# A change to a kernel

A Trainium2 kernel in Tile. Each change is traced through the code before it is run; then its result is given, and at the end why.

## The inputs

From the reference program:

~~~python
D_MODEL = 1024
BATCH = 1
SEQ = 512
DEPTH = 2
DEC_BATCH = 1
DEC_SEQ = 512
PAST_LEN = 128
ATT_HEADS = 8
ATT_KV_HEADS = 2
ATT_GROUP = ATT_HEADS // ATT_KV_HEADS
ATT_HEAD_DIM = 64
WINDOW = 128
ATT_BLOCK = 128
ROPE_THETA = 500000.0
ROPE_DIM = ATT_HEAD_DIM // 4
HG_HEADS = 8
HG_KEY_DIM = 64
HG_VAL_DIM = 64
HG_CHUNK = 64
D_FF = 4 * D_MODEL
ALPHA = (2 * DEPTH) ** 0.25
BETA = (8 * DEPTH) ** -0.25
LN_EPS = 1e-5
RMS_EPS = 1e-6
ATT_Q = ATT_HEADS * ATT_HEAD_DIM
ATT_KV = ATT_KV_HEADS * ATT_HEAD_DIM
HG_K = HG_HEADS * HG_KEY_DIM
HG_V = HG_HEADS * HG_VAL_DIM
SPLIT_SIZES = (ATT_Q, ATT_KV, ATT_KV, HG_K, HG_K, HG_K, HG_V, HG_V, D_MODEL, D_MODEL)
D_IN = sum(SPLIT_SIZES)
kernel_name = 'hybrid_gated_swa_hgrn2_encoder'
_drawn_inputs = setup_inputs
def setup_inputs(seed: int = 0) -> dict:
    key = jax.random.key(seed)
    ks = jax.random.split(key, 16)
    n = jax.random.normal
    f32 = jnp.float32
    return {
        'x_prompt': n(ks[0], (BATCH, SEQ, D_MODEL), f32),
        'x_sample': n(ks[1], (DEC_BATCH, DEC_SEQ, D_MODEL), f32),
        'w_in': n(ks[2], (DEPTH, D_MODEL, D_IN), f32) * D_MODEL ** -0.5,
        'att_sink': n(ks[3], (DEPTH, ATT_HEADS), f32) * 0.5,
        'hgrn_lb': n(ks[4], (DEPTH, 2, HG_K), f32) * 0.5,
        'hgrn_norm_g': 1.0 + 0.02 * n(ks[5], (DEPTH, HG_VAL_DIM), f32),
        'w_proj_att': n(ks[6], (DEPTH, ATT_Q, D_MODEL), f32) * ATT_Q ** -0.5,
        'w_proj_hgrn': n(ks[7], (DEPTH, HG_V, D_MODEL), f32) * HG_V ** -0.5,
        'w_out': n(ks[8], (DEPTH, D_MODEL, D_MODEL), f32) * (D_MODEL ** -0.5 * BETA),
        'ln1_g': 1.0 + 0.02 * n(ks[9], (DEPTH, D_MODEL), f32),
        'ln1_b': 0.02 * n(ks[10], (DEPTH, D_MODEL), f32),
        'w_ff1': n(ks[11], (DEPTH, D_MODEL, D_FF), f32) * D_MODEL ** -0.5,
        'w_ff2': n(ks[12], (DEPTH, D_FF, D_MODEL), f32) * (D_FF ** -0.5 * BETA),
        'ln2_g': 1.0 + 0.02 * n(ks[13], (DEPTH, D_MODEL), f32),
        'ln2_b': 0.02 * n(ks[14], (DEPTH, D_MODEL), f32),
    }
def setup_inputs(seed=0):
    import zlib
    import numpy as np
    out = dict(_drawn_inputs(seed))
    spreads = {}
    factors = {'att_sink': 8.0, 'hgrn_lb': 6.963, 'hgrn_norm_g': 8.0}
    for name, (base, spread) in spreads.items():
        noise = np.random.default_rng([zlib.crc32(name.encode()), seed]).standard_normal(out[name].shape)
        drawn = base * np.exp(spread * noise) if base else spread * noise
        out[name] = __import__('jax').numpy.asarray(drawn.astype(out[name].dtype))
    for name, factor in factors.items():
        out[name] = (out[name] * factor).astype(out[name].dtype)
    return out
~~~

## The kernel

This version passes the check below. Parts that the changes do not touch are left out, as marked.

~~~python
from contextlib import ExitStack
import numpy as np
import concourse.bass as bass
import concourse.tile as tile
from concourse import mybir
from concourse._compat import with_exitstack
F32 = mybir.dt.float32
F32R = mybir.dt.float32r
U8 = mybir.dt.uint8
AF = mybir.ActivationFunctionType
ALU = mybir.AluOpType
AX = mybir.AxisListType
PSUM = bass.MemoryType.PSUM
DEPTH = 2
D = 1024
SEQ = 512
NG = 2
P = 128
KT = D // P
DFF = 4 * D
ALPHA = (2 * DEPTH) ** 0.25
LN_EPS = 1e-5
RMS_EPS = 1e-6
NEG = -1.0e30
ROPE_THETA = 500000.0
ROPE_DIM = 16
C_AQ, C_AK, C_AV = 0, 512, 640
C_HQ, C_FF, C_FB, C_HI, C_HG = 768, 1280, 1792, 2304, 2816
C_GA, C_GB = 3328, 4352
K_COS, K_SIN, K_MASK, K_ID, K_ONE, K_END = 0, 512, 1024, 1408, 1536, 1664
LEVELS = (1, 2, 4, 8, 16, 32, 64)
MASKED = LEVELS[:-1]
M_ID = 2 * len(MASKED) * 32
M_END = M_ID + 64
def shape_constants():
    half = ROPE_DIM // 2
    inv = np.power(
        np.float32(ROPE_THETA),
        -np.arange(0, ROPE_DIM, 2, dtype=np.float32) / np.float32(ROPE_DIM),
    ).astype(np.float32)
    ang = np.arange(SEQ, dtype=np.float32)[None, :] * inv[:, None]
    c = np.zeros((P, K_END), np.float32)
    m = np.zeros((P, M_END), np.float32)
    c[:, K_COS:K_COS + SEQ] = 1.0
    for r in range(P):
        d = r % 64
        if d < ROPE_DIM:
            c[r, K_COS:K_COS + SEQ] = np.cos(ang[d % half])
            c[r, K_SIN:K_SIN + SEQ] = np.sin(ang[d % half]) * (-1.0 if d < half else 1.0)
    q = np.arange(P)[:, None]
    j = np.arange(P)[None, :]
    c[:, K_MASK:K_MASK + P] = np.where(j >= q, 0.0, NEG)
    c[:, K_MASK + 2 * P:K_MASK + 3 * P] = np.where(j <= q, 0.0, NEG)
    c[:, K_ID:K_ID + P] = np.eye(P, dtype=np.float32)
    c[:, K_ONE:K_ONE + P] = np.where(q // 64 == j // 64, 1.0 / 64.0, 0.0)
    s = np.arange(P)[:, None]
    i = np.arange(32)[None, :]
    for d in range(2):
        for n, h in enumerate(MASKED):
            o = (d * len(MASKED) + n) * 32
            same = (s % 64) // (2 * h) == i // h
            m[:, o:o + 32] = same & ((s % (2 * h)) // h == d)
    m[:, M_ID:] = s % 64 == np.arange(64)[None, :]
    return c, m
@with_exitstack
def tile_encoder_trunk(
    ctx: ExitStack,
    tc: tile.TileContext,
    x_prompt, x_sample, w_in, att_sink, hgrn_lb, hgrn_norm_g, w_proj_att, w_proj_hgrn,
    w_out, ln1_g, ln1_b, w_ff1, w_ff2, ln2_g, ln2_b, cst, msk,
    y_prompt, y_sample,
):
    nc = tc.nc
    glob = ctx.enter_context(tc.tile_pool(name="glob", bufs=1))
    psum = ctx.enter_context(tc.tile_pool(name="psum", bufs=4, space=PSUM))
    dram = ctx.enter_context(tc.tile_pool(name="dram", bufs=1, space=bass.MemoryType.DRAM))
    xin = [x_prompt[0], x_sample[0]]
    yout = [y_prompt[0], y_sample[0]]
    x_res = dram.tile([NG * SEQ, D], F32, name="x_res")
    o_sp = [dram.tile([8, P, NG * SEQ], F32, name=f"o_sp{l}") for l in range(DEPTH)]
    gates = [dram.tile([2, KT, P, NG * SEQ], F32, name=f"gates{l}") for l in range(DEPTH)]
    def mm_ps():
        return psum.tile([P, 512], F32, tag="mm", name="mm")
    def sm_ps():
        return psum.tile([P, 512], F32, tag="sm", name="sm")
    def raw_tile():
        return glob.tile([P, 1024], F32, tag="raw", name="raw", bufs=3)
    def w_tile():
        return glob.tile([P, 2, 1024], F32R, tag="w", name="w", bufs=3)
    def slots(pool):
        return lambda: pool.tile([P, 2048], F32R, tag="X", name="X", bufs=8)
    ident = glob.tile([P, P], F32, name="ident")
    nc.scalar.dma_start(ident, cst[:, K_ID:K_ID + P])
    def split(hi, lo, src, eng=None):
        nc.scalar.copy(hi, src)
        (eng or nc.gpsimd).tensor_tensor(lo, src, hi.bitcast(F32), op=ALU.subtract)
    def load_w(srcs):
        raw = raw_tile()
        rv = raw.rearrange("p (k n) -> p k n", n=P)
        k = 0
        for s in srcs:
            n = s.shape[0] // P
            nc.sync.dma_start(rv[:, k:k + n, :], s.rearrange("(k p) n -> p k n", p=P))
            k += n
        w = w_tile()
        split(w[:, 0, :k * P], w[:, 1, :k * P], raw[:, :k * P])
        return w.rearrange("p a (k n) -> p a k n", n=P)
    def mm3(ps, steps):
        n = len(steps)
        for i, (ah, al, bh, bl) in enumerate(steps):
            nc.tensor.matmul(ps, ah, bh, start=(i == 0), stop=False)
            nc.tensor.matmul(ps, ah, bl, start=False, stop=False)
            nc.tensor.matmul(ps, al, bh, start=False, stop=(i == n - 1))
    class Fm:
        def __init__(self, alloc):
            self.t = {
                (g, q, a): alloc().rearrange("p (k t) -> p k t", t=SEQ)
                for g in range(NG) for q in range(2) for a in range(2)
            }
        def at(self, g, k, a):
            return self.t[g, k // 4, a][:, k % 4, :]
        def put(self, j, nat):
            g, t0 = divmod(j * P, SEQ)
            for q in range(2):
# ... lines 125 to 134 left out
                )
    def project(w, x, g, ks=range(KT)):
        ps = mm_ps()
        mm3(ps, [(w[:, 0, i], w[:, 1, i], x.at(g, k, 0), x.at(g, k, 1)) for i, k in enumerate(ks)])
        return ps
    def layer_norm(y, gb, st):
        s6 = st.tile([P, 2, nc.vector.BN_STATS_DIM], F32, tag="s6", name="s6", bufs=2)
        for n in range(2):
            nc.vector.bn_stats(s6[:, n], y[:, n * 512:(n + 1) * 512])
        mv = st.tile([P, nc.vector.BN_AGGR_DIM], F32, tag="mv", name="mv", bufs=2)
        nc.vector.bn_aggr(mv, s6)
        rs = st.tile([P, 1], F32, tag="rs", name="rs", bufs=2)
        nc.vector.tensor_scalar(rs, mv[:, 1:2], LN_EPS, None, op0=ALU.add)
        nc.scalar.activation(out=rs, in_=rs, func=AF.Sqrt)
        nc.vector.reciprocal(rs, rs)
        for n in range(2):
            h = slice(n * 512, (n + 1) * 512)
            nc.vector.scalar_tensor_tensor(
                y[:, h], y[:, h], mv[:, 0:1], gb[0][n], op0=ALU.subtract, op1=ALU.mult
            )
            nc.vector.scalar_tensor_tensor(
                y[:, h], y[:, h], rs, gb[1][n], op0=ALU.mult, op1=ALU.add
            )
    def gate_maker(l, x, pool):
        todo = [(w, m) for w in range(2) for m in range(KT)]
        def gate(n=1):
            for _ in range(n):
                if not todo:
                    return
                which, m = todo.pop(0)
                c0 = (C_GA, C_GB)[which] + m * P
                w = load_w([w_in[l][:, c0:c0 + P]])
                for g in range(NG):
                    gt = pool.tile([P, SEQ], F32, tag="gt", name="gt", bufs=2)
                    nc.scalar.activation(out=gt, in_=project(w, x, g), func=AF.Sigmoid)
                    nc.sync.dma_start(gates[l][which, m][:, g * SEQ:(g + 1) * SEQ], gt)
                    yield
        return gate
    def hgrn(l, x, gate):
        with tc.tile_pool(name=f"hg{l}", bufs=1) as hp:
            mk = hp.tile([P, M_END], U8, name="mk")
            mk_raw = raw_tile()
            nc.sync.dma_start(mk_raw[:, :M_END], msk)
            nc.vector.tensor_copy(mk, mk_raw[:, :M_END])
            ones = hp.tile([P, P], F32, name="ones")
            nc.sync.dma_start(ones, cst[:, K_ONE:K_ONE + P])
            bd = [[hp.tile([P, 2, 256], F32, name=f"bd{g}{d}") for d in range(2)] for g in range(NG)]
            bd0 = hp.tile([P, 2, SEQ], F32, name="bd0")
            at = [hp.tile([P, 4, 2, P], F32, name=f"at{g}") for g in range(NG)]
            st = [hp.tile([P, 2, 3, P], F32, name=f"st{g}") for g in range(NG)]
            for t in bd[0] + bd[1] + [bd0] + at + st:
                nc.gpsimd.memset(t, 0.0)
            def t2k():
                return hp.tile([P, SEQ], F32, tag="t2k", name="t2k", bufs=8)
            def prep(p, u):
                for col in (C_FF, C_FB, C_HQ, C_HI, C_HG):
                    if l == 0 and p == 0 and col == C_FF:
                        w = w_first
                    else:
                        w = load_w([w_in[l][:, col + p * P:col + (p + 1) * P]])
                    for g in range(NG):
                        ps = project(w, x, g)
                        r = u[g]
                        if col in (C_FF, C_FB):
                            d = int(col == C_FB)
                            f = t2k()
                            nc.scalar.activation(out=f, in_=ps, func=AF.Sigmoid)
                            if l:
                                nc.gpsimd.tensor_scalar(
                                    f, f, oml[:, d, p:p + 1], lb[:, d, p:p + 1], op0=ALU.mult, op1=ALU.add
                                )
                            k = hp.tile([P, SEQ], F32, tag="K", name="K", bufs=8)
                            nc.gpsimd.tensor_scalar(k, f, -1.0, 1.0, op0=ALU.mult, op1=ALU.add)
                            r["f", d], r["k", d] = f, k
                        elif col == C_HQ:
                            sg = t2k()
                            nc.scalar.activation(out=sg, in_=ps, func=AF.Sigmoid)
                            q = t2k()
                            nc.vector.scalar_tensor_tensor(
                                q, ps, 0.125, sg, op0=ALU.mult, op1=ALU.mult
                            )
                            for d in range(2):
                                qd = hp.tile([P, SEQ], F32, tag="Q", name="Q", bufs=8)
                                nc.vector.tensor_tensor(qd, q, r["f", d], op=ALU.mult)
                                r["q", d] = qd
                            r["q0"] = q
                        elif col == C_HI:
                            vt = t2k()
                            nc.scalar.copy(vt, ps)
                            ps = sm_ps()
                            for c in range(4):
                                s = slice(c * P, (c + 1) * P)
                                nc.tensor.transpose(ps[:, s], vt[:, s], ident)
                            v = hp.tile([P, 4, P], F32, tag="V", name="V", bufs=3)
                            nc.scalar.copy(v, ps)
                            r["v"] = v
                        else:
                            sg = t2k()
                            nc.scalar.activation(out=sg, in_=ps, func=AF.Sigmoid)
                            hg = hp.tile([P, SEQ], F32, tag="hg", name="hg", bufs=3)
                            nc.vector.tensor_tensor(hg, ps, sg, op=ALU.mult)
                            r["hg"] = hg
                        yield
            def diagonal(g, r):
                kd = hp.tile([P, SEQ], F32, tag="kd", name="kd", bufs=1)
                nc.vector.tensor_tensor(kd, r["k", 0], r["k", 1], op=ALU.add)
                q = r["q0"]
                for h in range(2):
                    hs = slice(64 * h, 64 * h + 64)
                    nc.scalar.copy(bd0[hs, h, :], q[hs, :])
                pd = sm_ps()
                for c in range(4):
                    for i in range(2):
                        t = slice(c * P + 64 * i, c * P + 64 * i + 64)
                        nc.tensor.matmul(
                            pd[64 * i:64 * i + 64, c * P:(c + 1) * P].rearrange("p (e t) -> p e t", e=2),
                            kd[:, t], bd0[:, :, t], start=True, stop=True,
                        )
                for i in range(2):
                    hs = slice(64 * i, 64 * i + 64)
                    nc.vector.copy_predicated(
                        at[g][hs, :, :, hs].rearrange("p c e t -> p (c e) t"),
                        mk[hs, M_ID:M_ID + 64].unsqueeze(1).to_broadcast([64, 8, 64]),
                        pd[hs].rearrange("p (c t) -> p c t", t=64),
                    )
            def pick(g, d, r, h):
                rq = 1 - d
                qv = r["q", d].rearrange("p (n two h) -> p n two h", two=2, h=h)
                for e in range(2):
                    hs = slice(64 * e, 64 * e + 64)
                    src = qv[hs, :, rq, :]
                    dst = bd[g][d][hs, e, :].rearrange("p (n h) -> p n h", h=h)
                    if e:
                        nc.vector.tensor_copy(dst, src)
                    else:
                        nc.scalar.copy(dst, src)
            def grow(d, r, h):
                nb = SEQ // (2 * h)
                rq, rk = 1 - d, d
                qv = r["q", d].rearrange("p (n two h) -> p n two h", two=2, h=h)
                kv = r["k", d].rearrange("p (n two h) -> p n two h", two=2, h=h)
                tv = r["f", d].rearrange("p (n two) -> p n two", two=2)
                bc = [P, nb, h]
                nc.vector.tensor_tensor(
                    qv[:, :, rq, :], qv[:, :, rq, :],
                    tv[:, :, rk].unsqueeze(2).to_broadcast(bc), op=ALU.mult,
                )
                nc.vector.tensor_tensor(
                    kv[:, :, rk, :], kv[:, :, rk, :],
                    tv[:, :, rq].unsqueeze(2).to_broadcast(bc), op=ALU.mult,
                )
                nt = hp.tile([P, nb], F32, tag=f"tot{h}", name="tot", bufs=4)
                nc.vector.tensor_tensor(nt, tv[:, :, 0], tv[:, :, 1], op=ALU.mult)
                r["f", d] = nt
            def near(g, d, r, n, h):
                rq = 1 - d
                k, b = r["k", d], bd[g][d]
                ps = sm_ps()
                for c in range(4):
                    for i in range(2):
                        nc.tensor.matmul(
                            ps[64 * i:64 * i + 64, c * 64:(c + 1) * 64].rearrange("p (e t) -> p e t", e=2),
                            k[:, c * P + 64 * i:c * P + 64 * i + 64],
                            b[:, :, c * 64 + 32 * i:c * 64 + 32 * i + 32], start=True, stop=True,
                        )
                o = (d * len(MASKED) + n) * 32
                for i in range(2):
                    hs = slice(64 * i, 64 * i + 64)
                    nc.vector.copy_predicated(
                        at[g][hs, :, :, hs].rearrange(
                            "p c e (n two h) -> p (c e) n two h", two=2, h=h)[:, :, :, rq, :],
                        mk[hs, o:o + 32].rearrange("p (n h) -> p n h", h=h).unsqueeze(1)
                        .to_broadcast([64, 8, 32 // h, h]),
                        ps[hs, :256].rearrange("p (c n h) -> p c n h", c=8, h=h),
                    )
            def far(g, r):
                ps = sm_ps()
                for c in range(4):
                    for d in range(2):
                        hs = slice(64 * d, 64 * d + 64)
                        nc.tensor.matmul(
                            ps[hs, c * P:(c + 1) * P].rearrange("p (e t) -> p e t", e=2),
                            r["k", d][:, c * P + 64 * d:c * P + 64 * d + 64],
                            bd[g][d][:, :, c * 64:(c + 1) * 64], start=True, stop=True,
                        )
                for d in range(2):
                    hs = slice(64 * d, 64 * d + 64)
                    nc.scalar.copy(
                        at[g][hs, :, :, 64 - 64 * d:128 - 64 * d].rearrange("p c e t -> p (c e) t"),
                        ps[hs].rearrange("p (c t) -> p c t", t=64),
                    )
            def states(g, d, r):
                S, v = st[g], r["v"]
                cs = (0, 1, 2) if d == 0 else (3, 2, 1)
                ps = sm_ps()
                for i, c in enumerate(cs):
                    nc.tensor.transpose(
                        ps[:, i * P:(i + 1) * P], r["k", d][:, c * P:(c + 1) * P], ident
                    )
                kn = hp.tile([P, 3, P], F32, tag="kn", name="kn", bufs=2)
                nc.scalar.copy(kn, ps[:, :3 * P])
                ps = sm_ps()
                for i, c in enumerate(cs):
                    nc.tensor.matmul(
                        ps[:, i * P:(i + 1) * P], kn[:, i], v[:, c], start=True, stop=True
                    )
                for i, c in enumerate(cs):
                    for e in range(2):
                        hs = slice(64 * e, 64 * e + 64)
                        dst = S[hs, d, i, hs]
                        src = ps[hs, i * P + 64 * e:i * P + 64 * e + 64]
                        if i == 0:
                            nc.vector.tensor_copy(dst, src)
                        else:
                            nc.vector.scalar_tensor_tensor(
                                dst, S[hs, d, i - 1, hs], r["f", d][hs, c:c + 1], src,
                                op0=ALU.mult, op1=ALU.add,
                            )
            def finish(p, g, r):
                A, S, v = at[g], st[g], r["v"]
                po = sm_ps()
                for c in range(4):
                    s = slice(c * P, (c + 1) * P)
                    for e in range(2):
                        hs = slice(64 * e, 64 * e + 64)
                        nc.tensor.matmul(po[hs, s], v[:, c, hs], A[:, c, e], start=True, stop=False)
                    if c > 0:
                        nc.tensor.matmul(po[:, s], S[:, 0, c - 1], r["q", 0][:, s], start=False, stop=(c == 3))
                    if c < 3:
                        nc.tensor.matmul(po[:, s], S[:, 1, 2 - c], r["q", 1][:, s], start=False, stop=True)
                sq = t2k()
                nc.scalar.activation(out=sq, in_=po, func=AF.Square)
                pm = sm_ps()
                nc.tensor.matmul(pm, ones, sq, start=True, stop=True)
                rstd = t2k()
                nc.scalar.activation(out=rstd, in_=pm, func=AF.Ln, bias=RMS_EPS)
                nc.scalar.activation(out=rstd, in_=rstd, func=AF.Exp, scale=-0.5)
                o = t2k()
                nc.vector.scalar_tensor_tensor(
                    o, po, normg[:, l:l + 1], rstd, op0=ALU.mult, op1=ALU.mult
                )
                nc.vector.tensor_tensor(o, o, r["hg"], op=ALU.mult)
                nc.sync.dma_start(o_sp[l][4 + p][:, g * SEQ:(g + 1) * SEQ], o)
            def units(p, u):
                for g in range(NG):
                    diagonal(g, u[g])
                yield
                for n, h in enumerate(LEVELS):
                    for d in range(2):
                        for g in range(NG):
                            pick(g, d, u[g], h)
                            if h < 64:
                                near(g, d, u[g], n, h)
                                grow(d, u[g], h)
                    if h == 64:
                        for g in range(NG):
                            far(g, u[g])
                            for d in range(2):
                                grow(d, u[g], h)
                    yield
                for g in range(NG):
                    for d in range(2):
                        states(g, d, u[g])
                yield
                for g in range(NG):
                    finish(p, g, u[g])
                yield
            def blank():
                return [dict() for _ in range(NG)]
            u = blank()
            for _ in prep(0, u):
# ... lines 406 to 410 left out
    def weave(main, fill):
        for _ in main:
            next(fill, None)
        for _ in fill:
            pass
    def attention(l, x, gate):
        with tc.tile_pool(name=f"at{l}", bufs=1) as ap:
            tab = ap.tile([P, K_ID], F32, name="tab")
# ... lines 419 to 421 left out
            part = [ap.tile([P, SEQ], F32, name=f"part{i}") for i in range(2)]
# ... lines 423 to 425 left out
            def t2k():
                return ap.tile([P, SEQ], F32, tag="t2k", name="t2k", bufs=4)
            def rope_dup(ps, scale):
# ... lines 429 to 439 left out
                for e in range(2):
                    hs, os = slice(64 * e, 64 * e + 64), slice(64 - 64 * e, 128 - 64 * e)
                    z = ap.tile([P, SEQ], F32, tag="dup", name="dup", bufs=6)
# ... lines 443 to 447 left out
            def prep_k():
                w = load_w([w_in[l][:, C_AK:C_AK + P]])
                for g in range(NG):
                    for e, z in enumerate(rope_dup(project(w, x, g), 1.0)):
                        for a in range(2):
                            kst[g, e, a] = ap.tile([P, SEQ], F32R, name=f"kst{g}{e}{a}")
                        nc.scalar.copy(kst[g, e, 0], z)
                        nc.vector.tensor_tensor(
                            kst[g, e, 1], z, kst[g, e, 0].bitcast(F32), op=ALU.subtract
                        )
            def prep_v():
                w = load_w([w_in[l][:, C_AV:C_AV + P]])
                for g in range(NG):
                    vt = t2k()
                    nc.scalar.copy(vt, project(w, x, g))
                    ps = sm_ps()
                    for c in range(4):
                        s = slice(c * P, (c + 1) * P)
                        nc.tensor.transpose(ps[:, s], vt[:, s], ident)
                    vn[g] = ap.tile([P, 4, P], F32, name=f"vn{g}")
                    nc.scalar.copy(vn[g], ps)
            def prep_q(p):
                w = load_w([w_in[l][:, C_AQ + p * P:C_AQ + (p + 1) * P]])
                for g in range(NG):
                    qst[p, g] = []
                    for e, z in enumerate(rope_dup(project(w, x, g), 0.125)):
                        t = ap.tile([P, SEQ], F32R, tag="qs", name="qs", bufs=8)
                        nc.scalar.copy(t, z)
                        os = slice(64 - 64 * e, 128 - 64 * e)
                        nc.vector.tensor_tensor(t[os], z[os], t[os].bitcast(F32), op=ALU.subtract)
                        qst[p, g].append(t)
            def span(b):
                k0, k1 = max(b - 1, 0), min(b + 2, 4)
                return k0, k1, (k1 - k0) * P
            def scores(p, g):
                kv, qs = p // 2, qst[p, g]
                m = ap.tile([P, 3, 8], F32, tag="m", name="m", bufs=2)
                den = ap.tile([P, 2, 8], F32, tag="den", name="den", bufs=2)
                sc = {}
                for e in range(2):
                    h = l * 8 + 2 * p + e
                    for b in range(4):
# ... lines 490 to 497 left out
                        s = ap.tile([P, 3 * P], F32, tag="s", name="s", bufs=16)
# ... lines 499 to 521 left out
            def values(p, g, sc, den):
                kv = p // 2
                po = sm_ps()
                for b in range(4):
                    k0, k1, n = span(b)
                    pts = []
                    for e in range(2):
# ... lines 529 to 538 left out
                        pt = ap.tile([P, 3 * P], F32, tag="pt", name="pt", bufs=4)
# ... lines 540 to 548 left out
                o = ap.tile([P, SEQ], F32, tag="o", name="o", bufs=2)
# ... lines 550 to 568 left out
    xpool = tc.tile_pool(name="X0", bufs=1)
    a_tile = slots(xpool.__enter__())
    xT = Fm(a_tile)
    with tc.tile_pool(name="x0", bufs=1) as x0:
        xs = []
        for j in range(8):
            if j == 4:
                w_first = load_w([w_in[0][:, C_FF:C_FF + P]])
            t = x0.tile([P, D], F32, name=f"x0{j}")
# ... lines 578 to 582 left out
    sink = glob.tile([P, DEPTH * 8], F32, name="sink")
# ... lines 584 to 586 left out
    normg = glob.tile([P, DEPTH], F32, name="normg")
    for h in range(2):
        nc.sync.dma_start(normg[64 * h:64 * h + 64, :], hgrn_norm_g.rearrange("l e -> e l"))
    lbraw = glob.tile([P, DEPTH, 2, 4], F32, name="lbraw")
# ... lines 591 to 593 left out
    lb = glob.tile([P, 2, 4], F32, name="lb")
    oml = glob.tile([P, 2, 4], F32, name="oml")
    lmx = glob.tile([P, 2, 4], F32, name="lmx")
    lex = glob.tile([P, 2, 2, 4], F32, name="lex")
# ... lines 598 to 605 left out
    def x_rows(l, j):
        g, r = divmod(j, 4)
        if l == 0:
            return xin[g][r * P:(r + 1) * P, :]
        return x_res[j * P:(j + 1) * P, :]
    for l in range(DEPTH):
        last = l == DEPTH - 1
        with tc.tile_pool(name=f"gt{l}", bufs=1) as gpool:
# ... lines 614 to 626 left out
        xnext = tc.tile_pool(name=f"X{l + 1}", bufs=1, side=("right", "left")[l % 2])
        c_tile = slots(xnext.__enter__())
        with tc.tile_pool(name=f"ff{l}", bufs=1) as fp:
            def acc_tile():
                return fp.tile([P, D], F32, tag="acc", name="acc", bufs=8)
            def t512():
                return fp.tile([P, 512], F32, tag="t512", name="t512", bufs=5)
            mx = Fm(c_tile)
            branch = []
            for which, wp, ks in ((1, w_proj_hgrn, range(4, 8)), (0, w_proj_att, range(4))):
                for m_ in range(KT):
# ... lines 638 to 643 left out
                    for g in range(NG):
# ... lines 645 to 656 left out
                        nc.vector.tensor_tensor(mx.at(g, m_, 1), b, hi.bitcast(F32), op=ALU.subtract)
            def load_rows(src, eng=None, early=False):
                raw = raw_tile()
                nc.sync.dma_start(raw, src)
                t = w_tile() if early else a_tile().rearrange("p (a n) -> p a n", a=2)
                split(t[:, 0], t[:, 1], raw, eng)
                return t
            def load_ln(gain, bias):
                gb = []
                for v in (gain, bias):
                    hs = []
                    for n in range(2):
                        t = t512()
                        nc.sync.dma_start(
                            t, v[l, n * 512:(n + 1) * 512].unsqueeze(0).to_broadcast([P, 512])
                        )
                        hs.append(t)
                    gb.append(hs)
                return gb
            wo = [load_rows(w_out[l][k * P:(k + 1) * P, :], (nc.vector, nc.gpsimd)[k % 2], k < 2) for k in range(KT)]
            gb = load_ln(ln1_g, ln1_b)
            acc = []
            x1 = Fm(c_tile)
            for j in range(8):
                y = acc_tile()
                nc.sync.dma_start(y, x_rows(l, j))
                g, r = divmod(j, 4)
                ts = slice(r * P, (r + 1) * P)
                for n in range(2):
                    h = slice(n * 512, (n + 1) * 512)
                    ps = mm_ps()
                    mm3(ps, [
                        (mx.at(g, k, 0)[:, ts], mx.at(g, k, 1)[:, ts], wo[k][:, 0, h], wo[k][:, 1, h])
                        for k in range(KT)
                    ])
                    nc.vector.scalar_tensor_tensor(
                        y[:, h], y[:, h], ALPHA, ps, op0=ALU.mult, op1=ALU.add
# ... lines 694 to 698 left out
            def ff1(f):
                w = load_w([w_ff1[l][:, f * P:(f + 1) * P]])
                hd = a_tile().rearrange("p (a g t) -> p a g t", a=2, g=NG)
                for g in range(NG):
                    ps = project(w, x1, g)
                    t = t512()
# ... lines 705 to 711 left out
            def ff2(j, fs, hid, w2, first):
                g, r = divmod(j, 4)
                ts = slice(r * P, (r + 1) * P)
                for n in range(2):
# ... lines 716 to 724 left out
                    )
            def load_w2(f, eng=None, early=False):
                return load_rows(w_ff2[l][f * P:(f + 1) * P, :], eng, early)
            NF = DFF // P
# ... lines 729 to 762 left out
_INS = ['x_prompt', 'x_sample', 'w_in', 'att_sink', 'hgrn_lb', 'hgrn_norm_g', 'w_proj_att',
        'w_proj_hgrn', 'w_out', 'ln1_g', 'ln1_b', 'w_ff1', 'w_ff2', 'ln2_g', 'ln2_b']
_OUTS = [((1, 512, 1024), 'float32'), ((1, 512, 1024), 'float32')]
def kernel(**inputs):
# ... lines 767 to 775 left out
    for name, a in named:
        arrays[f"in_{name}_dram"] = a
        args.append(nc.dram_tensor(f"in_{name}_dram", a.shape, _mybir.dt.from_np(a.dtype), kind="ExternalInput").ap())
    for i, (shape, dtype) in enumerate(_OUTS):
        dt = _mybir.dt.from_np(_np.dtype(dtype))
        args.append(nc.dram_tensor(f"out_{i}_dram", shape, dt, kind="ExternalOutput").ap())
# ... lines 782 to 787 left out
~~~

## The check

Each version is built for the chip and then run in the instruction-level simulator with its race detector on. The run must end, and the outputs must be finite and agree with the reference within bounds. A version can fail by a data race, a semaphore race, a deadlock, NaN or inf, wrong values, a read of memory that it has not written, or a refusal by the build. The simulator fills memory that was never written with NaN and refuses most reads of bytes that still belong to an earlier tile. Tile gives a tile its slot at its first write; tiles of one tag take their slots in the order in which the code first writes them, while other ready work may be reordered; a deadlock over slots is found when the kernel is built.

## Change 1, to the kernel above

~~~diff
--- before.py
+++ after.py
@@ -29,9 +29,8 @@
 C_GA, C_GB = 3328, 4352
 K_COS, K_SIN, K_MASK, K_ID, K_ONE, K_END = 0, 512, 1024, 1408, 1536, 1664
 LEVELS = (1, 2, 4, 8, 16, 32, 64)
-MASKED = LEVELS[:-1]
-M_ID = 2 * len(MASKED) * 32
-M_END = M_ID + 64
+SHORT = LEVELS[:5]
+M_END = (1 + len(SHORT)) * 32
 def shape_constants():
     half = ROPE_DIM // 2
     inv = np.power(
@@ -54,13 +53,11 @@
     c[:, K_ID:K_ID + P] = np.eye(P, dtype=np.float32)
     c[:, K_ONE:K_ONE + P] = np.where(q // 64 == j // 64, 1.0 / 64.0, 0.0)
     s = np.arange(P)[:, None]
+    r = s % 32
     i = np.arange(32)[None, :]
-    for d in range(2):
-        for n, h in enumerate(MASKED):
-            o = (d * len(MASKED) + n) * 32
-            same = (s % 64) // (2 * h) == i // h
-            m[:, o:o + 32] = same & ((s % (2 * h)) // h == d)
-    m[:, M_ID:] = s % 64 == np.arange(64)[None, :]
+    m[:, :32] = r == i
+    for n, h in enumerate(SHORT):
+        m[:, (n + 1) * 32:(n + 2) * 32] = (r // (2 * h) == i // (2 * h)) & (r // h != i // h)
     return c, m
 @with_exitstack
 def tile_encoder_trunk(
@@ -178,14 +175,14 @@
             nc.vector.tensor_copy(mk, mk_raw[:, :M_END])
             ones = hp.tile([P, P], F32, name="ones")
             nc.sync.dma_start(ones, cst[:, K_ONE:K_ONE + P])
-            bd = [[hp.tile([P, 2, 256], F32, name=f"bd{g}{d}") for d in range(2)] for g in range(NG)]
-            bd0 = hp.tile([P, 2, SEQ], F32, name="bd0")
+            bd = [hp.tile([P, 2, SEQ], F32, name=f"bd{g}") for g in range(NG)]
+            near = [hp.tile([P, 4, 2, 32], F32, name=f"near{g}") for g in range(NG)]
             at = [hp.tile([P, 4, 2, P], F32, name=f"at{g}") for g in range(NG)]
             st = [hp.tile([P, 2, 3, P], F32, name=f"st{g}") for g in range(NG)]
-            for t in bd[0] + bd[1] + [bd0] + at + st:
+            for t in bd + near + at + st:
                 nc.gpsimd.memset(t, 0.0)
             def t2k():
-                return hp.tile([P, SEQ], F32, tag="t2k", name="t2k", bufs=8)
+                return hp.tile([P, SEQ], F32, tag="t2k", name="t2k", bufs=5)
             def prep(p, u):
                 for col in (C_FF, C_FB, C_HQ, C_HI, C_HG):
                     if l == 0 and p == 0 and col == C_FF:
@@ -197,15 +194,16 @@
                         r = u[g]
                         if col in (C_FF, C_FB):
                             d = int(col == C_FB)
-                            f = t2k()
+                            if not d:
+                                r["f"] = hp.tile([P, 2, SEQ], F32, tag="F", name="F", bufs=3)
+                                r["k"] = hp.tile([P, 2, SEQ], F32, tag="K", name="K", bufs=4)
+                            f = r["f"][:, 1 - d]
                             nc.scalar.activation(out=f, in_=ps, func=AF.Sigmoid)
                             if l:
                                 nc.gpsimd.tensor_scalar(
                                     f, f, oml[:, d, p:p + 1], lb[:, d, p:p + 1], op0=ALU.mult, op1=ALU.add
                                 )
-                            k = hp.tile([P, SEQ], F32, tag="K", name="K", bufs=8)
-                            nc.gpsimd.tensor_scalar(k, f, -1.0, 1.0, op0=ALU.mult, op1=ALU.add)
-                            r["f", d], r["k", d] = f, k
+                            nc.gpsimd.tensor_scalar(r["k"][:, d], f, -1.0, 1.0, op0=ALU.mult, op1=ALU.add)
                         elif col == C_HQ:
                             sg = t2k()
                             nc.scalar.activation(out=sg, in_=ps, func=AF.Sigmoid)
@@ -213,10 +211,10 @@
                             nc.vector.scalar_tensor_tensor(
                                 q, ps, 0.125, sg, op0=ALU.mult, op1=ALU.mult
                             )
-                            for d in range(2):
-                                qd = hp.tile([P, SEQ], F32, tag="Q", name="Q", bufs=8)
-                                nc.vector.tensor_tensor(qd, q, r["f", d], op=ALU.mult)
-                                r["q", d] = qd
+                            r["q"] = hp.tile([P, 2, SEQ], F32, tag="Q", name="Q", bufs=4)
+                            nc.vector.tensor_tensor(
+                                r["q"], q.unsqueeze(1).to_broadcast([P, 2, SEQ]), r["f"], op=ALU.mult
+                            )
                             r["q0"] = q
                         elif col == C_HI:
                             vt = t2k()
@@ -235,87 +233,78 @@
                             nc.vector.tensor_tensor(hg, ps, sg, op=ALU.mult)
                             r["hg"] = hg
                         yield
-            def diagonal(g, r):
-                kd = hp.tile([P, SEQ], F32, tag="kd", name="kd", bufs=1)
-                nc.vector.tensor_tensor(kd, r["k", 0], r["k", 1], op=ALU.add)
-                q = r["q0"]
-                for h in range(2):
-                    hs = slice(64 * h, 64 * h + 64)
-                    nc.scalar.copy(bd0[hs, h, :], q[hs, :])
-                pd = sm_ps()
-                for c in range(4):
-                    for i in range(2):
-                        t = slice(c * P + 64 * i, c * P + 64 * i + 64)
-                        nc.tensor.matmul(
-                            pd[64 * i:64 * i + 64, c * P:(c + 1) * P].rearrange("p (e t) -> p e t", e=2),
-                            kd[:, t], bd0[:, :, t], start=True, stop=True,
-                        )
-                for i in range(2):
-                    hs = slice(64 * i, 64 * i + 64)
-                    nc.vector.copy_predicated(
-                        at[g][hs, :, :, hs].rearrange("p c e t -> p (c e) t"),
-                        mk[hs, M_ID:M_ID + 64].unsqueeze(1).to_broadcast([64, 8, 64]),
-                        pd[hs].rearrange("p (c t) -> p c t", t=64),
-                    )
-            def pick(g, d, r, h):
-                rq = 1 - d
-                qv = r["q", d].rearrange("p (n two h) -> p n two h", two=2, h=h)
+            def keys(r, h):
+                return bass.AP(
+                    r["k"].tensor, r["k"].offset, [list(r["k"].ap[0]), [2 * h, SEQ // (2 * h)], [SEQ + h, 2], [1, h]]
+                )
+            def queries(r, h):
+                return bass.AP(
+                    r["q"].tensor, r["q"].offset, [list(r["q"].ap[0]), [2 * h, SEQ // (2 * h)], [SEQ + h, 2], [1, h]]
+                )
+            def spread(g, src):
                 for e in range(2):
                     hs = slice(64 * e, 64 * e + 64)
-                    src = qv[hs, :, rq, :]
-                    dst = bd[g][d][hs, e, :].rearrange("p (n h) -> p n h", h=h)
+                    dst = bd[g][hs, e, :]
+                    if len(src.shape) == 4:
+                        dst = dst.rearrange("p (n x h) -> p n x h", x=2, h=src.shape[3])
                     if e:
-                        nc.vector.tensor_copy(dst, src)
+                        nc.vector.tensor_copy(dst, src[hs])
                     else:
-                        nc.scalar.copy(dst, src)
-            def grow(d, r, h):
-                nb = SEQ // (2 * h)
-                rq, rk = 1 - d, d
-                qv = r["q", d].rearrange("p (n two h) -> p n two h", two=2, h=h)
-                kv = r["k", d].rearrange("p (n two h) -> p n two h", two=2, h=h)
-                tv = r["f", d].rearrange("p (n two) -> p n two", two=2)
-                bc = [P, nb, h]
-                nc.vector.tensor_tensor(
-                    qv[:, :, rq, :], qv[:, :, rq, :],
-                    tv[:, :, rk].unsqueeze(2).to_broadcast(bc), op=ALU.mult,
-                )
-                nc.vector.tensor_tensor(
-                    kv[:, :, rk, :], kv[:, :, rk, :],
-                    tv[:, :, rq].unsqueeze(2).to_broadcast(bc), op=ALU.mult,
-                )
-                nt = hp.tile([P, nb], F32, tag=f"tot{h}", name="tot", bufs=4)
-                nc.vector.tensor_tensor(nt, tv[:, :, 0], tv[:, :, 1], op=ALU.mult)
-                r["f", d] = nt
-            def near(g, d, r, n, h):
-                rq = 1 - d
-                k, b = r["k", d], bd[g][d]
+                        nc.scalar.copy(dst, src[hs])
+            def quads(g, lhs, swap):
                 ps = sm_ps()
                 for c in range(4):
-                    for i in range(2):
+                    for i in range(4):
+                        o = c * P + 32 * (i ^ swap)
                         nc.tensor.matmul(
-                            ps[64 * i:64 * i + 64, c * 64:(c + 1) * 64].rearrange("p (e t) -> p e t", e=2),
-                            k[:, c * P + 64 * i:c * P + 64 * i + 64],
-                            b[:, :, c * 64 + 32 * i:c * 64 + 32 * i + 32], start=True, stop=True,
+                            ps[32 * i:32 * i + 32, c * 64:(c + 1) * 64].rearrange("p (e t) -> p e t", e=2),
+                            lhs(c, i), bd[g][:, :, o:o + 32], start=True, stop=True,
+                            tile_position=(0, 32 * i),
                         )
-                o = (d * len(MASKED) + n) * 32
-                for i in range(2):
-                    hs = slice(64 * i, 64 * i + 64)
-                    nc.vector.copy_predicated(
-                        at[g][hs, :, :, hs].rearrange(
-                            "p c e (n two h) -> p (c e) n two h", two=2, h=h)[:, :, :, rq, :],
-                        mk[hs, o:o + 32].rearrange("p (n h) -> p n h", h=h).unsqueeze(1)
-                        .to_broadcast([64, 8, 32 // h, h]),
-                        ps[hs, :256].rearrange("p (c n h) -> p c n h", c=8, h=h),
+                return ps
+            def keep(g, ps, n):
+                nc.vector.copy_predicated(
+                    near[g].rearrange("p c e t -> p (c e) t"),
+                    mk[:, n * 32:(n + 1) * 32].unsqueeze(1).to_broadcast([P, 8, 32]),
+                    ps[:, :256].rearrange("p (c t) -> p c t", t=32),
+                )
+            def diagonal(g, r):
+                kd = hp.tile([P, SEQ], F32, tag="kx", name="kd", bufs=2)
+                nc.vector.tensor_tensor(kd, r["k"][:, 0], r["k"][:, 1], op=ALU.add)
+                spread(g, r["q0"])
+                keep(g, quads(g, lambda c, i: kd[:, c * P + 32 * i:c * P + 32 * i + 32], 0), 0)
+            def short(g, r, n, h):
+                spread(g, queries(r, h))
+                kx = hp.tile([P, SEQ], F32, tag="kx", name="kx", bufs=2)
+                nc.scalar.copy(kx.rearrange("p (n x h) -> p n x h", x=2, h=h), keys(r, h))
+                ps = quads(g, lambda c, i: kx[:, c * P + 32 * i:c * P + 32 * i + 32], 0)
+                keep(g, ps, n + 1)
+            def middle(g, r):
+                spread(g, queries(r, 32))
+                ps = quads(
+                    g, lambda c, i: r["k"][:, i % 2, c * P + 32 * i:c * P + 32 * i + 32], 1
+                )
+                A, N = at[g], near[g]
+                for i in range(4):
+                    hs = slice(32 * i, 32 * i + 32)
+                    o = 32 * (i ^ 1)
+                    eng = nc.scalar.copy if i % 2 else nc.vector.tensor_copy
+                    eng(
+                        A[hs, :, :, o:o + 32].rearrange("p c e t -> p (c e) t"),
+                        ps[hs, :256].rearrange("p (c t) -> p c t", t=32),
                     )
+                    nc.vector.tensor_copy(A[hs, :, :, hs], N[hs])
             def far(g, r):
+                spread(g, queries(r, 64))
                 ps = sm_ps()
                 for c in range(4):
                     for d in range(2):
                         hs = slice(64 * d, 64 * d + 64)
+                        o = c * P + 64 * (1 - d)
                         nc.tensor.matmul(
                             ps[hs, c * P:(c + 1) * P].rearrange("p (e t) -> p e t", e=2),
-                            r["k", d][:, c * P + 64 * d:c * P + 64 * d + 64],
-                            bd[g][d][:, :, c * 64:(c + 1) * 64], start=True, stop=True,
+                            r["k"][:, d, c * P + 64 * d:c * P + 64 * d + 64],
+                            bd[g][:, :, o:o + 64], start=True, stop=True,
                         )
                 for d in range(2):
                     hs = slice(64 * d, 64 * d + 64)
@@ -323,13 +312,30 @@
                         at[g][hs, :, :, 64 - 64 * d:128 - 64 * d].rearrange("p c e t -> p (c e) t"),
                         ps[hs].rearrange("p (c t) -> p c t", t=64),
                     )
+            def grow(r, h):
+                nb = SEQ // (2 * h)
+                t = r["f"]
+                qx = queries(r, h)
+                tq = bass.AP(
+                    t.tensor, t.offset + 1, [list(t.ap[0]), [2, nb], [2 * nb - 1, 2], [0, h]]
+                )
+                nc.vector.tensor_tensor(qx, qx, tq, op=ALU.mult)
+                tv = t.rearrange("p d (n two) -> p d n two", two=2)
+                for d in range(2):
+                    kv = r["k"][:, d].rearrange("p (n two h) -> p n two h", two=2, h=h)[:, :, d]
+                    nc.vector.tensor_tensor(
+                        kv, kv, tv[:, 1 - d, :, 1 - d].unsqueeze(2).to_broadcast([P, nb, h]), op=ALU.mult
+                    )
+                nt = hp.tile([P, 2, nb], F32, tag=f"tot{h}", name="tot", bufs=2)
+                nc.vector.tensor_tensor(nt, tv[:, :, :, 0], tv[:, :, :, 1], op=ALU.mult)
+                r["f"] = nt
             def states(g, d, r):
                 S, v = st[g], r["v"]
                 cs = (0, 1, 2) if d == 0 else (3, 2, 1)
                 ps = sm_ps()
                 for i, c in enumerate(cs):
                     nc.tensor.transpose(
-                        ps[:, i * P:(i + 1) * P], r["k", d][:, c * P:(c + 1) * P], ident
+                        ps[:, i * P:(i + 1) * P], r["k"][:, d, c * P:(c + 1) * P], ident
                     )
                 kn = hp.tile([P, 3, P], F32, tag="kn", name="kn", bufs=2)
                 nc.scalar.copy(kn, ps[:, :3 * P])
@@ -347,7 +353,7 @@
                             nc.vector.tensor_copy(dst, src)
                         else:
                             nc.vector.scalar_tensor_tensor(
-                                dst, S[hs, d, i - 1, hs], r["f", d][hs, c:c + 1], src,
+                                dst, S[hs, d, i - 1, hs], r["f"][hs, 1 - d, c:c + 1], src,
                                 op0=ALU.mult, op1=ALU.add,
                             )
             def finish(p, g, r):
@@ -359,9 +365,9 @@
                         hs = slice(64 * e, 64 * e + 64)
                         nc.tensor.matmul(po[hs, s], v[:, c, hs], A[:, c, e], start=True, stop=False)
                     if c > 0:
-                        nc.tensor.matmul(po[:, s], S[:, 0, c - 1], r["q", 0][:, s], start=False, stop=(c == 3))
+                        nc.tensor.matmul(po[:, s], S[:, 0, c - 1], r["q"][:, 1, s], start=False, stop=(c == 3))
                     if c < 3:
-                        nc.tensor.matmul(po[:, s], S[:, 1, 2 - c], r["q", 1][:, s], start=False, stop=True)
+                        nc.tensor.matmul(po[:, s], S[:, 1, 2 - c], r["q"][:, 0, s], start=False, stop=True)
                 sq = t2k()
                 nc.scalar.activation(out=sq, in_=po, func=AF.Square)
                 pm = sm_ps()
@@ -380,17 +386,14 @@
                     diagonal(g, u[g])
                 yield
                 for n, h in enumerate(LEVELS):
-                    for d in range(2):
-                        for g in range(NG):
-                            pick(g, d, u[g], h)
-                            if h < 64:
-                                near(g, d, u[g], n, h)
-                                grow(d, u[g], h)
-                    if h == 64:
-                        for g in range(NG):
+                    for g in range(NG):
+                        if h < 32:
+                            short(g, u[g], n, h)
+                        elif h == 32:
+                            middle(g, u[g])
+                        else:
                             far(g, u[g])
-                            for d in range(2):
-                                grow(d, u[g], h)
+                        grow(u[g], h)
                     yield
                 for g in range(NG):
                     for d in range(2):
@@ -673,24 +676,38 @@
                         hs.append(t)
                     gb.append(hs)
                 return gb
-            wo = [load_rows(w_out[l][k * P:(k + 1) * P, :], (nc.vector, nc.gpsimd)[k % 2], k < 2) for k in range(KT)]
+            wo = [load_rows(w_out[l][k * P:(k + 1) * P, :], (nc.vector, nc.gpsimd)[k % 2]) for k in range(KT)]
             gb = load_ln(ln1_g, ln1_b)
             acc = []
             x1 = Fm(c_tile)
+            lead = 2
+            pend = {}
+            def out_proj(j, n, k):
+                if k == 0:
+                    pend[j, n] = mm_ps()
+                g, r = divmod(j, 4)
+                ts = slice(r * P, (r + 1) * P)
+                h = slice(n * 512, (n + 1) * 512)
+                mh, ml = mx.at(g, k, 0)[:, ts], mx.at(g, k, 1)[:, ts]
+                wh, wl = wo[k][:, 0, h], wo[k][:, 1, h]
+                nc.tensor.matmul(pend[j, n], mh, wh, start=(k == 0), stop=False)
+                nc.tensor.matmul(pend[j, n], ml, wh, start=False, stop=False)
+                nc.tensor.matmul(pend[j, n], mh, wl, start=False, stop=(k == KT - 1))
             for j in range(8):
                 y = acc_tile()
                 nc.sync.dma_start(y, x_rows(l, j))
-                g, r = divmod(j, 4)
-                ts = slice(r * P, (r + 1) * P)
+                if j == 0:
+                    for k in range(KT):
+                        for i in range(lead):
+                            for n in range(2):
+                                out_proj(i, n, k)
                 for n in range(2):
                     h = slice(n * 512, (n + 1) * 512)
-                    ps = mm_ps()
-                    mm3(ps, [
-                        (mx.at(g, k, 0)[:, ts], mx.at(g, k, 1)[:, ts], wo[k][:, 0, h], wo[k][:, 1, h])
-                        for k in range(KT)
-                    ])
+                    if j >= lead:
+                        for k in range(KT):
+                            out_proj(j, n, k)
                     nc.vector.scalar_tensor_tensor(
-                        y[:, h], y[:, h], ALPHA, ps, op0=ALU.mult, op1=ALU.add
+                        y[:, h], y[:, h], ALPHA, pend.pop((j, n)), op0=ALU.mult, op1=ALU.add
                     )
                 layer_norm(y, gb, fp)
                 acc.append(y)
~~~

### Trace

1. The diff in order.
   - Constants: `MASKED`/`M_ID` go. `SHORT` has 5 levels and `M_END` falls from 448 to 192. The masks become 32 wide with r = s % 32.
   - `hgrn` pool: `bd` becomes two [P,2,512] tiles, `bd0` goes, `near{g}` is new, and tag t2k falls from 8 to 5.
   - `prep`: new tag F (3 bufs, [P,2,512]). K and Q become 4 bufs of [P,2,512].
   - `diagonal`, `pick`, `near`, `far`, `grow` become `keys`, `queries`, `spread`, `quads`, `keep`, `diagonal`, `short`, `middle`, `far`, `grow`. Tag kd (1) becomes kx (2), and tot has 2 bufs of double size.
   - `states`, `finish`: new indices only.
   - `load_rows` for `wo` loses `early`. `out_proj` keeps up to four mm banks open in `pend`.

2. Masks. Are all pairs inside a 32-block kept? Mask 0 is r == i. Level h takes pairs in the same 2h block but in different halves, h = 1..16. Two distinct positions below 32 split at exactly one such level, so all 32x32 pairs are rewritten for every p.

3. Hand-built patterns. `queries` maps (n,x,j) to 2hn + x(512+h) + j.
   - h=1: x=0 gives even positions of slot 0, and x=1 gives odd positions of slot 1.
   - Slot 0 of F and Q is d=1 (`r["f"][:, 1 - d]`), whose query half was `rq = 0`. Slot 1 is d=0 with half 1. These agree.
   - `keys` uses K indexed by d: first half of d=0, second half of d=1, which is the old `rk = d`.
   - h=64, last element: 3·128 + 576 + 63 = 1023, inside the 1024-element row. Every later dimension stays in the partition, as the Trainium skill's SBUF page requires.

4. `grow`. `tq` starts at 1 with steps 2 and 2nb−1. x=0 reads slot 0 at 2n+1, and x=1 reads 2nb+2n, slot 1 at 2n. The old factor was `tv[:, :, rk]`, with rk=1 for d=1 and rk=0 for d=0: equal. For keys, `tv[:, 1 - d, :, 1 - d]` is the old rq factor in the right slot. After h=64, nt is [P,2,4], and `states` reads `[hs, 1 - d, c]`, which is written.

5. `quads`. Four column tiles at PSUM partitions 0/32/64/96 have K=128 and M=32, and position (0,32i) matches the output start. Can one `start=True` spoil another result? Each matmul is a complete group, and clearing bits leaves data. All share one row tile, so the different-row-tile collision does not arise. Columns reach 4·64 = 256, which `keep` reads as [P,8,32]; every one is written.

6. `middle` and `far`. i even uses k[:,0], i odd k[:,1], against queries at 32(i^1): the other half of the 64-block. A receives block (i, i^1) from ps and block (i, i) from near. `far` with d=0 pairs first-half keys with queries at 64..127. The 16 blocks of a 128 square are 4 near, 4 middle, 8 far, so A is complete. ACT and VectorE both read ps in `middle`; Tile serializes same-bank accesses.

7. Slots.
   - `yield` in `prep` sits inside `for g`, so each `next` covers one (column, g). If the unit loop is woven with the next `prep`, as `weave` suggests (lines 406-410 are left out), the F of the next g0 takes the third slot after `diagonal`. The F of the next g1 comes after the h=1 `grow`, the last reader of the old F.
   - t2k: two `q0` stay live until the next `diagonal`, leaving three. Does `finish` need more? sq is read by the `pm` matmul before rstd is written, and then rstd and o are live. It fits, slots coming from a free pool.
   - kx, tot, K and Q have a slot for each live tile.

8. `out_proj`. `pend` holds (0,0), (0,1), (1,0), (1,1): four mm banks of four. j=0 and j=1 pop them before j=2 asks for one. Each bank has its own group: start at k=0, stop at k=7. The three products are the old ones in a different order. `wo` takes eight X slots, of eight, after the readers of the tiles that held them. No cycle shows here.

9. Space while `hgrn` is open, bytes per partition.
   - `hp` before: bd 8192, bd0 4096, at 8192, st 6144, t2k 16384, K 16384, Q 16384, V 6144, hg 6144, kd 2048, tot 508·4·4 = 8128, kn 3072, ones 512, mk 448. Sum 102272.
   - `hp` after: bd 8192, near 2048, at 8192, st 6144, t2k 10240, F 12288, K 16384, Q 16384, V 6144, hg 6144, kx 4096, tot 508·2·4·2 = 8128, kn 3072, ones 512, mk 192. Sum 108160.
   - The growth is 5888.

10. What else is live.
    - glob: ident 512, raw 3·4096 = 12288, w 3·8192 = 24576, and small tiles (sink 64, normg 8, lbraw 64, lb/oml/lmx 96, lex 64), about 296. Sum about 37672.
    - The X pool feeding x: 8·8192 = 65536.
    - `gt`: 2·2048 = 4096, if `gpool` is the pool handed to `gate_maker` and encloses `hgrn`. Lines 614-626 are left out, but the pool is named gt and `hgrn` takes `gate`.
    - Outside `hp`: 107304.
    - Before: 209576. After: 215464.

11. Against the limit. The Trainium skill's SBUF page gives 224 KiB less 16 KiB of DMA scratch, about 208 KiB = 212992 bytes. The old total left 3416 bytes; the new one is over by 2472. Does a passing phase show a higher limit? The feed-forward phase holds 37672 + 2·65536 + acc 32768 + t512 10240 = 211752 plus small statistics tiles, which stays just under 212992 and is consistent with it. Without gt the new total would be 211368 and would fit, so the result turns on gt being open around `hgrn`.

12. Weighing. The arithmetic of masks, patterns, blocks and slots closes, and the four open accumulation banks close on `pend.pop`. What remains is the SBUF total in `hgrn`: shrinking t2k by 6144 and bd by 4096 does not pay for F 12288, near 2048 and the second kx 2048. The forecast is a refusal for lack of space, met at the build before anything runs. The doubts are the unseen pool nesting and the "about" in the limit.

Verdict before the run: the build refuses it (chance of passing: 30 in 100).

### Result

The version was refused by the build.

~~~text
ValueError: Not enough space for pool "hg0" with 105.625 kb per partition, max_allocated=0 in MemoryType.SB. There was 103.03125 kb per partition left
  Pool allocated at kernel.py:171
  line 800, in kernel: tile_encoder_trunk(tc, *args)
~~~

## Trying a fix

Step 9 found this fault: its 108160 bytes for `hp` are the message's 105.625 kb for "hg0". The 103.03125 kb left are 105504 bytes, so a repair must free 2656. One `kx` slot and one `t2k` slot free 4096; one `t2k` slot alone cannot.

~~~diff
--- before.py
+++ after.py
@@ -183,5 +183,5 @@
                 nc.gpsimd.memset(t, 0.0)
             def t2k():
-                return hp.tile([P, SEQ], F32, tag="t2k", name="t2k", bufs=5)
+                return hp.tile([P, SEQ], F32, tag="t2k", name="t2k", bufs=4)
             def prep(p, u):
                 for col in (C_FF, C_FB, C_HQ, C_HI, C_HG):
@@ -270,5 +270,5 @@
                 )
             def diagonal(g, r):
-                kd = hp.tile([P, SEQ], F32, tag="kx", name="kd", bufs=2)
+                kd = hp.tile([P, SEQ], F32, tag="kx", name="kd", bufs=1)
                 nc.vector.tensor_tensor(kd, r["k"][:, 0], r["k"][:, 1], op=ALU.add)
                 spread(g, r["q0"])
@@ -276,5 +276,5 @@
             def short(g, r, n, h):
                 spread(g, queries(r, h))
-                kx = hp.tile([P, SEQ], F32, tag="kx", name="kx", bufs=2)
+                kx = hp.tile([P, SEQ], F32, tag="kx", name="kx", bufs=1)
                 nc.scalar.copy(kx.rearrange("p (n x h) -> p n x h", x=2, h=h), keys(r, h))
                 ps = quads(g, lambda c, i: kx[:, c * P + 32 * i:c * P + 32 * i + 32], 0)
~~~

The pool falls to 104064 bytes, 1440 below the space left. Each `kx` tile is read only by its own `quads`, so one slot closes no cycle. With two `q0` tiles live, `finish` has two `t2k` slots: `sq` is free after `pm`, leaving `rstd` and `o`. The remaining risk is a fault the refusal hid, in the hand-built patterns, `tile_position`, or the slots of left-out lines. Chance of passing: 81 in 100.

The patched version passed the check.

The run confirms that the smaller pool fits and that its slots close no cycle; the patched version was not run on a chip. The fault is cured. Given up are the change's second `kx` slot, so the next `kx` copy waits for the last `quads`, and the fifth `t2k` slot. The forecast's two live `q0` tiles in `finish` rest on left-out lines. `tag="F"` with `bufs=2` would also free 4096 bytes, untested.

## Why change 1 failed

The message gives the rule that a pool must fit whole in the space left to it. Step 9's sum equals the message's figure, which bears out that each tag counts its buffers times its bytes. Before the change the same sum over `hp` gave 102272 bytes, which fitted. The net growth of 5888 was more than the room that remained.

On a chip. The build refuses this version, so no program exists and nothing reaches a chip.

The trace in hindsight. Step 9 decided it, and its sums hold. Step 10 rested on left-out lines for the nesting of gt. Its "Outside `hp`: 107304" was a sum of printed tiles, and the figures built on it miss slightly. Step 11's "over by 2472" should be 2656. Its "old total left 3416 bytes" should be 3232, if the same space was left before the change and padding of small tiles is not counted. The 184 bytes between are not explained by the printed tiles as step 10 counts them, without padding. On the doubts of step 12, the message names neither the limit nor the pools around `hg0`, but the space it gives agrees, to those 184 bytes, with gt open and a limit of 212992. The patched version keeps the masks, patterns and four open banks of steps 2 to 6 and 8, and they passed there.

To carry over. When a change re-shapes tiles and buffer counts in a pool that nearly fills SBUF, sum every tag's buffers times bytes after the change, and compare that sum with the space the enclosing pools leave.
